# A change to a kernel

A Trainium2 kernel in raw Bass. Each change is traced through the code before it is run; then its result is given, and at the end why.

## The inputs

From the reference program:

~~~python
D_MODEL = 1024
BATCH = 1
SEQ = 256
DEPTH = 1
GDN_HEADS = 8
GDN_HEAD_DIM = 128
GDN_WIDTH = GDN_HEADS * GDN_HEAD_DIM
SSD_HEADS = 16
SSD_HEAD_DIM = 64
SSD_WIDTH = SSD_HEADS * SSD_HEAD_DIM
SSD_GROUPS = 2
SSD_STATE = 128
BC_WIDTH = SSD_GROUPS * SSD_STATE
MIX_WIDTH = GDN_WIDTH + SSD_WIDTH
CONV_K = 7
CHUNK = 64
N_EXPERTS = 16
EXPERT_FF = 512
EC_FACTOR = 2
EPS = 1e-6
DT_MIN = 1e-3
DT_MAX = 0.1
CONV_CH = 3 * GDN_WIDTH + SSD_WIDTH + 2 * BC_WIDTH
GATE_CH = GDN_WIDTH + SSD_WIDTH
SCALAR_CH = 4 * GDN_HEADS + 2 * SSD_HEADS
PROJ_OUT = CONV_CH + GATE_CH + SCALAR_CH
F32 = jnp.float32
DEPTH_2 = 2
BLOCK = 128
NEG = -1e30
MLA_HEADS = 8
MLA_Q_RANK = 256
MLA_KV_RANK = 128
MLA_NOPE = 64
MLA_ROPE = 32
MLA_V = 64
MLA_WIDTH = MLA_HEADS * MLA_V
ROPE_THETA = 10000.0
SWA_HEADS = 8
SWA_KV_HEADS = 2
SWA_GROUP = SWA_HEADS // SWA_KV_HEADS
SWA_HEAD_DIM = 64
SWA_WINDOW = 128
SWA_WIDTH = SWA_HEADS * SWA_HEAD_DIM
SWA_KV_WIDTH = SWA_KV_HEADS * SWA_HEAD_DIM
N_BRANCH = 3
def setup_inputs(seed=0):
    out = dict(first_inputs(seed))
    for name, value in second_inputs(seed + 1).items():
        if name != "x":
            out[name + "_2"] = value
    return out
def setup_inputs(seed=0):
    import zlib
    import numpy as np
    out = dict(_drawn_inputs(seed))
    spreads = {}
    factors = {'conv_b': 3.408,
     'gdn_norm_w': 4.728,
     'ssd_D': 5.606,
     'ssd_norm_w': 3.967,
     'norm2_w': 3.921,
     'b_ada_2': 2.773,
     'g_q_2': 8.0,
     'g_kv_2': 3.103,
     'sink_2': 28.578,
     'lam_k1_2': 8.0,
     'lam_k2_2': 19.842,
     'lam_q2_2': 2.817,
     'g_sub_2': 3.165}
    for name, (base, spread) in spreads.items():
        noise = np.random.default_rng([zlib.crc32(name.encode()), seed]).standard_normal(out[name].shape)
        drawn = base * np.exp(spread * noise) if base else spread * noise
        out[name] = __import__('jax').numpy.asarray(drawn.astype(out[name].dtype))
    for name, factor in factors.items():
        out[name] = (out[name] * factor).astype(out[name].dtype)
    return out
~~~

## The kernel

This version passes the check below. Parts that the changes do not touch are left out, as marked.

~~~python
import math
from contextlib import ExitStack
import concourse.bass as bass
from concourse import mybir
import numpy as np
P = 128
F32 = mybir.dt.float32
F32R = mybir.dt.float32r
ALU = mybir.AluOpType
ACT = mybir.ActivationFunctionType
AX_X = mybir.AxisListType.X
EPS = 1e-6
T = 256
TT = T // P
D = 1024
DK = D // P
GH, GD = 8, 128
# ... lines 18 to 20 left out
CONV_CH = 3 * GH * GD + SH * SP_ + 2 * SG * P
CT = CONV_CH // P
GATE_CH = GH * GD + SH * SP_
# ... lines 24 to 28 left out
MIX = GATE_CH
MT = MIX // P
# ... lines 31 to 46 left out
BLK = 4096
RING = 5
COLW = 512
HI = 2048
V_N1, V_N2, V_SSD, V_GDN, V_CB = 0, 8, 16, 24, 25
# ... lines 52 to 57 left out
MODS = 3 * DK
V_GSUB = V_BADA + L2 * MODS
V_C = V_GSUB + L2
class Steps:
    def __init__(self, sem, names):
        self.sem, self.names, self.n = sem, names.split(), 0
    def at(self, name, r=0):
        return r * len(self.names) + self.names.index(name) + 1
    def one(self, name):
        due = self.names[self.n % len(self.names)]
        assert due == name, (due, name)
        self.n += 1
        return 1
# ... lines 71 to 108 left out
def stream_plan():
    plan = [("w_in", 0, 0, DK, n * COLW, COLW) for n in range((CONV_CH + GATE_CH) // COLW)]
    for l in range(L2):
        plan += [("w_ada_2", l, 0, DK, n * COLW, COLW) for n in range(3 * D // COLW)]
    for k in range(0, MT, DK):
        plan += [("w_out", 0, k, DK, half * COLW, COLW) for half in range(2)]
    for g in range(NE // EG):
        for e in range(g * EG, (g + 1) * EG, 2):
            plan += [(w, (e, e + 1), k, DK // 2, 0, FF) for w in ("w_gate", "w_up") for k in (0, DK // 2)]
        for e in range(g * EG, (g + 1) * EG, 2):
            plan += [("w_down", (e, e + 1), k, FF // P // 2, 0, D) for k in (0, FF // P // 2)]
    for l in range(L2):
        for b in range(3):
            section = [("w_in_2", l, 0, DK, c0, n) for c0, n in SECTIONS[b]]
            plan += section if b == 0 else section[1:]
            gate = [("w_in_2", l, 0, DK, GATES0 + b * D + c * COLW, COLW) for c in range(2)]
            latent = [("w_uq_2", l, 0, RQ // P, 0, HM * QK_M), ("w_ukv_2", l, 0, RKV // P, 0, HM * (NOPE + VM))]
            plan += gate[0:1] + latent + gate[1:] if b == 0 else gate
            if b < 2:
                plan.append(("w_in_2", l, 0, DK, *SECTIONS[b + 1][0]))
            plan.append((("w_o_mla_2", "w_o_swa_2", "w_o_diff_2")[b], l, 0, BRANCH // P, 0, D))
        plan += [("w_out_2", l, 0, DK, half * COLW, COLW) for half in range(2)]
    return plan
# ... lines 132 to 135 left out
def hybrid_kernel(nc, A, out, scratch):
    plan = stream_plan()
    parts_of = [(n, i, -(-k * w // HI)) for n, (name, _, _, k, _, w) in enumerate(plan) if name in SPLIT
                for i in range(-(-k * w // HI))]
    n1, n2 = (next(n for n, block in enumerate(plan) if block[0] == name) for name in ("w_gate", "w_in_2"))
    slot = [n % 2 if n < n1 else RING if n == n1 + 5 else (n - n1 + (2 if n < n1 + 5 else 1)) % RING if n < n2 else (n - n2) % (RING - 1) for n in range(len(plan))]
    ctx = ExitStack()
    with ctx:
        def sem(name):
            return ctx.enter_context(nc.semaphore(name))
        def sb(name, *dims, where=None):
            return (where or ctx).enter_context(nc.sbuf_tensor(name, [P, *dims], F32))
        def twin(name, *dims, where=None):
            with ExitStack() as first:
                a = sb(name, *dims, where=first)
            return a, (where or ctx).enter_context(nc.sbuf_tensor(name + "_r", [P, *dims], F32R))
        bank = [ctx.enter_context(nc.psum_tensor(f"bank{i}", [P, 512], F32)) for i in range(8)]
        ring, ring_r = zip(*[twin(f"ring{i}", BLK) for i in range(RING - 1)])
        with ExitStack() as first:
# ... lines 155 to 160 stand in the diff
        xT, xT_r = twin("xT", DK, T)
        cols = sb("cols", 4 * P)
# ... lines 163 to 171 left out
        with ExitStack() as st:
# ... lines 173 to 192 left out
                ("halves_r", (TT, 2 * NSC)), ("gT_r", (TT, P)), ("hot_r", (NSC,))))
            bed = sb("bed", TT, 2 * GH, where=st)
# ... lines 195 to 201 stand in the diff
                wscal = sb("wscal", DK, SCAL, where=s2)
                acc = sb("acc", 4, T, where=s2)
# ... lines 204 to 209 left out
            free = cT[:, VT0:BT0, :].rearrange("p a n -> p (a n)")
            def tiles(lo, n):
                return free[:, lo * P:(lo + n) * P].rearrange("p (i n) -> p i n", i=n)
            def four(v, lo):
                return v[:, lo:lo + 4 * P].rearrange("p (i n) -> p i n", i=4)
            LT = ring[2][:].rearrange("p (h i n) -> p h i n", h=GH, i=4)
            qkd = ring[3][:].rearrange("p (h i n) -> p h i n", h=GH, i=4)
            nsq = [ring[3][:, i * 512:(i + 1) * 512] for i in range(8)]
            work4 = ring[RING - 1][:]
# ... lines 219 to 227 left out
            EE = [t.rearrange("p (d i) n -> p d (i n)", d=2) for t in (tiles(8, 8), ring[2][:, 0:1024].rearrange("p (i n) -> p i n", i=8))]
            W = [t.rearrange("p (j c) n -> p j c n", j=2) for t in (tiles(16, 4), ring[2][:, 1024:1536].rearrange("p (i n) -> p i n", i=4))]
            xw = [cT[:, KT0 + 2 * i:KT0 + 2 * i + 2, :].rearrange("p a n -> p (a n)") for i in range(4)]
            hst = [free[:, (24 + 4 * i) * P:(28 + 4 * i) * P] for i in range(2)]
# ... lines 232 to 238 stand in the diff
        bias = sb("bias", HS + HD, BIAS_W, where=post)
        ring += (bias[:].rearrange("p h n -> p (h n)"),)
# ... lines 241 to 243 left out
        with ExitStack() as st:
            xn2, xn2_r = twin("xn2", TT, D, where=st)
# ... lines 246 to 257 left out
            sel = w_hi_r[0][:, 0:TT * NE * CAP].rearrange("p (t n) -> p t n", t=TT)
# ... lines 259 to 271 left out
        with ExitStack() as st:
# ... lines 273 to 275 left out
            with ExitStack() as first:
                hp_r = first.enter_context(nc.sbuf_tensor("hp_r", [P, HI], F32R))
# ... lines 278 to 280 left out
            oT, oT_r = twin("oT", BRANCH // P, T, where=st)
# ... lines 282 to 289 left out
            with ExitStack() as first:
                hg_r = first.enter_context(nc.sbuf_tensor("hg_r", [P, HI], F32R))
# ... lines 292 to 312 left out
        landed = [sem(f"landed{i}") for i in range(RING + 1)]
# ... lines 314 to 327 left out
        def arrived(n):
            return 16 * sum(len(parts(plan[m])) for m in range(n + 1) if slot[m] == slot[n])
# ... lines 330 to 333 left out
        hi_done, lo_done = Steps(sem("hi_done"), "piece"), Steps(sem("lo_done"), "piece")
        hi_read = sem("hi_read")
        hi_home, home_of = [], {}
        for h, (n, i, m) in enumerate(parts_of):
            name, l, _, _, c0, w = plan[n]
# ... lines 339 to 346 left out
        homes = dict(w0=w_hi_r[0][:], w1=w_hi_r[1][:], q0=hq_r[:, 0, :], q1=hq_r[:, 1, :], g=hg_r[:], p=hp_r[:])
        def part_views(h):
            n, i, m = parts_of[h]
            nk, w = plan[n][3], plan[n][5]
            return [v[slot[n]][:, 0:nk * w].rearrange("p (k n) -> p k n", k=nk)[:, :, i * w // m:(i + 1) * w // m]
                    for v in (ring, ring_r)] + [homes[hi_home[h][0]][:, 0:nk * w // m].rearrange("p (k n) -> p k n", k=nk)]
        def piece(q):
            return [v[:, q % 2 * v.shape[1] // 2:(q % 2 + 1) * v.shape[1] // 2] for v in part_views(q // 2)]
        act_chain, dve_chain, pool_chain = sem("act_chain"), sem("dve_chain"), sem("pool_chain")
        front_pe = Steps(sem("front_pe"), "cols x0 x1 x2 x3 scal cs rows")
        front_act = Steps(sem("front_act"), "rms n0 n1 n2 n3 n4 n5 n6 n7 beta lnd eg ed")
        front_dve = Steps(sem("front_dve"), "cols xn0 xn1 g gc done halves rows")
# ... lines 359 to 366 left out
        gate_pe = Steps(sem("gate_pe"), "block")
        gate_act = Steps(sem("gate_act"), "block")
# ... lines 369 to 395 left out
        ada_pe = Steps(sem("ada_pe"), "rows cols")
        ada_act = Steps(sem("ada_act"), "rows")
        ada_dve = Steps(sem("ada_dve"), "cols")
        c_ready = sem("c_ready")
        mix_act = Steps(sem("mix_act"), "gdn ssd")
        mix_gdn, mix_ssd = Steps(sem("mix_gdn"), "mixed"), Steps(sem("mix_ssd"), "mixed")
# ... lines 402 to 407 stand in the diff
        N_MOE, N_ATT, N_BIAS = 1, 1 + 2 + 4, 2
        pre_pe = Steps(sem("pre_pe"), "table b0 b1 b2 b3 b4 b5 b6 b7 b8 b9 b10 b11 g0 g1 g2 g3")
# ... lines 410 to 412 left out
        rt_act = Steps(sem("rt_act"), "n0 n1 n2 rms exp hi0 hi1 affT")
# ... lines 414 to 426 left out
        ln_act = Steps(sem("ln_act"), "n0 n1 n2 n3")
# ... lines 428 to 449 left out
        def proj_jobs(b):
# ... lines 451 to 453 left out
            if b == 0:
                return [[("nat", 0, 512, t, [(cqkv[:, t, :], 0, 416, ACT.Copy, 1.0), (zb[:, t, 0:96], 416, 512, ACT.Silu, 1.0)]),
                         ("nat", 0, 416, t, [(zb[:, t, 96:512], 0, 416, ACT.Silu, 1.0)])] for t in range(TT)]
            if b == 1:
                return [[("T", i * 256, 256, None, [(flat(qbT[:, 2 * i:2 * i + 2, :]), 0, 512, ACT.Copy, DS ** -0.5)])
                         for i in range(2)],
                        [("T", 0, 128, None, [(kbT[:, 0, :], 0, 256, ACT.Copy, 1.0)]),
                         ("both", 0, 256, None, [(vb[:, t, :], 256 * t + 128, 256 * t + 256, ACT.Copy, 1.0) for t in range(TT)])],
                        [("nat", 0, 512, t, [(zb[:, t, :], 0, 512, ACT.Silu, 1.0)]) for t in range(TT)]]
            return [[("T", i * 256, 256, None, [(flat(dst[:, 2 * i:2 * i + 2, :]), 0, 512, ACT.Copy, s)]) for i in range(2)]
                    for dst, s in ((qcT, DD ** -0.5), (kcT, 1.0))] + \
                   [[("nat", 0, 512, t, [(vc[:, t, :], 0, 512, ACT.Copy, 1.0)]) for t in range(TT)]]
# ... lines 466 to 481 left out
        def conv_mine(pool):
            return [n for n in range(CT) if (n % 4 == 3 and n < CT - 1) == pool]
        def tap(n, j):
            c = V_CW + j // V_CW_TILE * P + j % V_CW_TILE * CT + n
            return cols[:, c:c + 1]
        block = ctx.enter_context(nc.Block())
        @block.sync
        def _(sp):
            sp.dma_start(xres[:], A["x"][0].rearrange("(t p) d -> p t d", p=P)).then_inc(load_x, 16)
            sp.dma_start(eye[:], A["tri"][:, 0, :]).then_inc(load_eye, 16)
            for i, (name, at, lo, n) in enumerate(ROW_LOADS):
                sp.dma_start(rows[at % P:at % P + n, at // P, :], A[name + "_rows"][lo:lo + n, :]).then_inc(load_rows, 16)
            sp.dma_start(wscal[:], A["w_in"][0].rearrange("(k p) n -> p k n", p=P)[:, :, PROJ - SCAL:PROJ]
                         ).then_inc(load_small, 16)
            for dst, name in ((brow, "dtb"), (arow, "alog"), (drow, "ssd_D")):
                lo = 0
                for part in (A[name] if isinstance(A[name], list) else [A[name]]):
                    n = part.shape[-1]
                    sp.dma_start(dst[:, lo:lo + n], part.to_broadcast([P, n])).then_inc(load_small, 16)
                    lo += n
            for n, (name, _, _, nk, _, w) in enumerate(plan):
                if slot[n] in slot[:n]:
# ... lines 504 to 509 stand in the diff
                        dst = dst.rearrange("p (k n) -> p k n", k=nk)
                    sp.dma_start(dst, src).then_inc(landed[slot[n]], 16)
                if n == 0:
                    sp.dma_start(tri[:], A["tri"]).then_inc(load_tri, 16)
                if n == 1:
                    for i in range(2):
                        sp.dma_start(w_r[:, :, i * NE:(i + 1) * NE], A["w_router"][0].rearrange("(k p) e -> p k e", p=P)
                                     ).then_inc(load_router, 16)
                    sp.dma_start(slots[:], A["slots"]).then_inc(load_router, 16)
                    sp.dma_start(n2_rows[:], A["norm2_w"][0].rearrange("(p k) -> p k", p=P)).then_inc(load_router, 16)
            sp.wait_ge(cmb_dve.sem, cmb_dve.at("done1"))
            for i in range(4):
                t, half = i // 2, i % 2
                sp.wait_ge(x_done, i + 1)
                sp.dma_start(out[0, t * P:(t + 1) * P, half * COLW:(half + 1) * COLW], xres[:, t, half * COLW:(half + 1) * COLW]
                             ).then_inc(stored, 16)
            sp.wait_ge(stored, 4 * 16)
        @block.tensor
        def _(pe):
            taken = [0]
            def take(name):
                n = taken[0]
                taken[0] += 1
                got, _, _, nk, _, w = plan[n]
                assert got == name, (got, name)
                nk *= len(parts(plan[n]))
                pe.wait_ge(landed[slot[n]], arrived(n))
                return ring[slot[n]][:, 0:nk * w].rearrange("p (k n) -> p k n", k=nk)
# ... lines 538 to 543 left out
            def take_split(name):
                n = taken[0]
                taken[0] += 1
                assert plan[n][0] == name and parts_of[part[0]][:2] == (n, 0), (plan[n], name)
                return parts_of[part[0]][2]
            def next_part():
# ... lines 550 to 552 left out
                _, lo, hi = part_views(h)
                return [hi, lo]
# ... lines 555 to 558 left out
            def mm(o, lhsT, rhs, start=True, stop=True):
                return release(nc.tensor.matmul(o, lhsT, rhs, start=start, stop=stop))
            def mm3(o, a, b, start, stop):
                mm(o, a[0], b[0], start, False)
                mm(o, a[0], b[1], False, False)
                return mm(o, a[1], b[0], False, stop)
# ... lines 565 to 570 left out
            last.then_inc(front_pe.sem, front_pe.one("cols"))
# ... lines 572 to 638 left out
            def kq_decay(h):
                if h == 0:
                    pe.wait_ge(conv_in.sem, CT)
# ... lines 642 to 658 left out
            def nat_bank(i):
                dst, t0, t, q = NAT[i]
                b = i % 4
                if i == 0:
                    pe.wait_ge(conv_out.sem, CT)
# ... lines 664 to 705 left out
            def ada_cols(n):
# ... lines 707 to 711 left out
                last.then_inc(ada_pe.sem, ada_pe.one("cols"))
# ... lines 713 to 724 left out
            for r in range(GH // 2):
# ... lines 726 to 764 left out
                for s in range(2):
# ... lines 766 to 769 left out
                    for i, (c, d) in enumerate(FIRST):
                        last = mm(q4(D_[s], i), Y[s][:, 2 * c + d, :], vnat[:, c, h * GD:(h + 1) * GD])
                    last.then_inc(p_.sem, p_.one("u"))
                for s in range(2):
# ... lines 774 to 776 left out
                    for i, (c, d) in enumerate(FIRST):
                        last = mm(q4(A_[s], i), knat[:, c, h * GD:(h + 1) * GD], LT[:, h, i, :])
                    last.then_inc(p_.sem, p_.one("S"))
                for s in range(2):
# ... lines 781 to 783 left out
                    for i, (c, d) in enumerate(SECOND):
                        last = mm(q4(B_[s], i), cT[:, KT0 + h, c * P:(c + 1) * P], LT[:, h, 2 + i, :])
                    last.then_inc(p_.sem, p_.one("K2"))
                    for i, (c, d) in enumerate(SECOND):
                        last = mm(q4(D_[s], i), cT[:, QT0 + h, c * P:(c + 1) * P], LT[:, h, 2 + i, :])
                    last.then_inc(p_.sem, p_.one("Q2"))
                for s in range(2):
# ... lines 791 to 793 left out
                    for i, (c, d) in enumerate(SECOND):
# ... lines 795 to 798 left out
                for s in range(2):
# ... lines 800 to 803 left out
                    for c, (f, w_) in enumerate(((0, 3), (2, 1))):
# ... lines 805 to 810 left out
            for gi in range(SG):
                for c in range(TT):
                    last = mm(q4(bank[0], 2 * gi + c), cT[:, BT0 + gi, c * P:(c + 1) * P], cT[:, CT0 + gi, c * P:(c + 1) * P])
            last.then_inc(ssdh_pe.sem, 1)
            def mix_transposes(i, b):
                if i == 0:
                    pe.wait_ge(mix_gdn.sem, 1)
# ... lines 818 to 825 stand in the diff
                last.then_inc(mixT_pe.sem, 1)
            for u in range(8):
                b = u % 2
# ... lines 829 to 834 left out
                else:
                    pe.wait_ge(ssds_act.sem, v + 1)
                    mm(bank[3][:], cT[:, CT0 + v // 2, (1 - sd) * P:(2 - sd) * P], hst[v % 2]
# ... lines 838 to 849 left out
                if u >= 4:
                    mix_transposes(u - 4, bank[0])
# ... lines 852 to 864 left out
                        pe.wait_ge(*((rt_act.sem, rt_act.at("n2")) if j == 0 else (rt_dve.sem, rt_dve.at("n3"))))
                    last = mm(bank[5][32 * j:32 * j + 32, 0:T], w_r[:, k, :], xT[:, k, :], half == 0, half == 1)
                return last
# ... lines 868 to 888 stand in the diff
            logit_sums(0)
            token_transposes(1)
            logit_sums(1).then_inc(rt_pe.sem, rt_pe.one("sums"))
# ... lines 892 to 1009 left out
            def job_bank(ahead=0):
                n = pj_pe.n + ahead
                _, j = branch_of(n)
# ... lines 1013 to 1146 left out
                            last.then_inc(tq_pe.sem, tq_pe.one("bank"))
# ... lines 1148 to 1220 left out
                        last.then_inc(ot_pe.sem, ot_pe.one("bank"))
# ... lines 1222 to 1238 left out
                        last.then_inc(ot_pe.sem, ot_pe.one("bank"))
# ... lines 1240 to 1265 left out
                        last.then_inc(yt_pe.sem, yt_pe.one("bank"))
# ... lines 1267 to 1285 left out
        def _(act):
# ... lines 1287 to 1291 left out
            def f(o, i, fn, scale=1.0, bias=0.0, **kw):
                return nc.scalar.activation(o, i, fn, scale=scale, bias=bias, **kw)
# ... lines 1294 to 1301 left out
            act.wait_ge(front_dve.sem, front_dve.at("cols"))
# ... lines 1303 to 1307 left out
            f(ccol[:], cols[:, V_C:V_C + DK], ACT.Silu).then_inc(c_ready, 1)
# ... lines 1309 to 1317 left out
            def conv_silu(n):
# ... lines 1319 to 1322 left out
                f(cT[:, n, :], acc[:, n % 4, :], ACT.Silu).then_inc(conv_out.sem, 1)
            def squares(i):
                act.wait_ge(conv_out.sem, 2 * i + 2)
                f(nsq[i], cT[:, 2 * i:2 * i + 2, :].rearrange("p a n -> p (a n)"), ACT.Square).then_inc(norm_sq.sem, 1)
            def inverse_norms(i0):
# ... lines 1328 to 1332 left out
                for i in range(i0, i0 + 4):
                    f(nsq[i], nsq[i], ACT.Exp, scale=-0.5).then_inc(norm_act.sem, 1)
            act.wait_ge(margins, 1)
            for n in range(CT):
# ... lines 1337 to 1344 left out
                f(acc[:, i, :], raw[:, i, 0:T], ACT.Identity, scale=cols[:, V_CW + n:V_CW + n + 1],
                  bias=cols[:, V_CB + n:V_CB + n + 1]).then_inc(conv_tap0.sem, 1)
# ... lines 1347 to 1363 left out
            def nat_copy(i):
# ... lines 1365 to 1370 left out
                f(o, v, ACT.Copy).then_inc(nat_out.sem, 1)
# ... lines 1372 to 1392 left out
            def delta_squares(r):
                for s in range(2):
                    h = 2 * r + s
                    act.wait_ge(gdn_dve[s].sem, gdn_dve[s].at("o", r))
                    for t in range(TT):
                        last = f(cT[:, h, t * P:(t + 1) * P], onat[:, t, h * GD:(h + 1) * GD], ACT.Square,
                                 accum_out=small[:, 8 + t * GH + h:9 + t * GH + h])
                return last
            for r in range(GH // 2):
# ... lines 1402 to 1406 left out
                def rows_out(n):
                    act.wait_ge(ada_pe.sem, ada_pe.at("rows", n))
                    f(ntmp[:, n % 2, :], bank[6][:], ACT.Copy).then_inc(ada_act.sem, ada_act.one("rows"))
                rows_out(3 * r)
                rows_out(3 * r + 1)
                for s, h, p_, d_, a_, o_ in each():
                    act.wait_ge(p_.sem, p_.at("X5", r))
                    f(X[s], bank[1 + 3 * s][:].rearrange("p (i n) -> p i n", i=4), ACT.Copy).then_inc(a_.sem, a_.one("X5"))
                rows_out(3 * r + 2)
                for s, h, p_, d_, a_, o_ in each():
                    act.wait_ge(p_.sem, p_.at("Y6", r))
                    f(Y[s], bank[2 + 3 * s][:].rearrange("p (i n) -> p i n", i=4), ACT.Copy).then_inc(a_.sem, a_.one("Y6"))
                for s, h, p_, d_, a_, o_ in each():
                    act.wait_ge(d_.sem, d_.at("us", r))
                    f(U[s][:, 0:2, :], bank[6 + s][:, 0:2 * P].rearrange("p (i n) -> p i n", i=2), ACT.Copy
                      ).then_inc(a_.sem, a_.one("u"))
                for s, h, p_, d_, a_, o_ in each():
                    act.wait_ge(p_.sem, p_.at("S", r))
                    f(LT[:, h, 2:4, :], bank[3 * s][:, 0:2 * P].rearrange("p (i n) -> p i n", i=2), ACT.Copy
                      ).then_inc(a_.sem, a_.one("S"))
                for s, h, p_, d_, a_, o_ in each():
                    act.wait_ge(p_.sem, p_.at("Q2", r))
                    for i, (c, d) in enumerate(((1, 0), (0, 1))):
                        last = f(QS[s][:, c, :], bank[6 + s][:, i * P:(i + 1) * P], ACT.Copy,
                                 scale=eg[:, c, d * GH + h:d * GH + h + 1])
                    last.then_inc(a_.sem, a_.one("Q2"))
            def ssd_exps(u):
# ... lines 1434 to 1436 left out
                for d in range(2):
                    for j in range(2):
                        for c in range(TT):
                            n, h = slice((2 * j + c) * P, (2 * j + c + 1) * P), d * SH + 2 * u + j
                            last = f(EE[u % 2][:, d, n], bank[1 + u % 2 + 3 * d][:, n], ACT.Exp, bias=lnd[:, c, h:h + 1])
                last.then_inc(ssd_exp.sem, ssd_exp.one("unit"))
            def state_copy(v):
                act.wait_ge(ssds_pe.sem, ssds_pe.at("h", v))
                f(hst[v % 2], bank[3][:], ACT.Copy).then_inc(ssds_act.sem, 1)
            ssd_exps(0)
            act.wait_ge(ssdh_pe.sem, 1)
            f(cbs.rearrange("p g n -> p (g n)"), bank[0][:], ACT.Copy).then_inc(ssdh_act.sem, ssdh_act.one("cb"))
# ... lines 1449 to 1452 left out
            link(f(r_, r_, ACT.Ln, scale=1.0 / GD, bias=EPS))
            f(r_, r_, ACT.Exp, scale=-0.5).then_inc(mix_act.sem, mix_act.one("gdn"))
            def mix_copy(i):
# ... lines 1456 to 1468 stand in the diff
                if u + 2 < 8:
                    ssd_exps(u + 2)
# ... lines 1471 to 1482 stand in the diff
                return f(xn2[:, t, half * COLW:(half + 1) * COLW], xres[:, t, half * COLW:(half + 1) * COLW], ACT.Square,
                         accum_out=small[:, q:q + 1])
            def token_copies(b):
                act.wait_ge(rt_pe.sem, rt_pe.at(f"x{b}"))
                for j in range(2):
                    k = 2 * b + j
                    last = f(xT[:, k, :], bank[b][:, j * T:(j + 1) * T], ACT.Copy, scale=cols[:, V_N2 + k:V_N2 + k + 1])
# ... lines 1490 to 1492 left out
            link(f(small[:, 4:6], small[:, 0:2], ACT.Identity, scale=1.0 / D, bias=EPS))
# ... lines 1494 to 1498 left out
            for t in range(TT):
                last = f(small[:, 6 + t:7 + t], small[:, 2 + t:3 + t], ACT.Ln, scale=1.0 / D, bias=small[:, 4 + t:5 + t])
            link(last)
            f(small[:, 6:8], small[:, 6:8], ACT.Exp, scale=-0.5).then_inc(rt_act.sem, rt_act.one("rms"))
            act.wait_ge(rt_act.sem, rt_act.at("rms"))
            def high_part(t):
                f(xn2[:, t, :], xres[:, t, :], ACT.Copy, scale=small[:, 6 + t:7 + t])
                f(xn2_hi[:, t, :], xres[:, t, :], ACT.Copy, scale=small[:, 6 + t:7 + t]).then_inc(rt_act.sem, rt_act.one(f"hi{t}"))
            act.wait_ge(rt_dve.sem, rt_dve.at("max"))
            for t in range(TT):
                last = f(aff[:, t, :], aff[:, t, :], ACT.Exp, scale=small[:, 6 + t:7 + t], accum_out=stat[:, 2 + t:3 + t])
# ... lines 1510 to 1513 left out
            f(affT[0:NE, :], bank[5][0:NE, 0:T], ACT.Copy).then_inc(rt_act.sem, rt_act.one("affT"))
            for k in range(DK):
                act.wait_ge(gat_pe.sem, k + 1)
                f(xsT[:, k, :], bank[4 + k % 4][:], ACT.Copy, scale=n2_rows[:, k:k + 1]).then_inc(gat_act.sem, 1)
            act.wait_ge(pre_dve.sem, pre_dve.at("lam"))
            f(lsum[:], lsum[:], ACT.Exp).then_inc(pre_act.sem, pre_act.one("lam"))
            def bias_out(h):
                act.wait_ge(pre_pe.sem, pre_pe.at(f"b{h}"))
                f(bias[:, h, :], bank[3 + 3 * (h % 2)][:, 0:BIAS_W], ACT.Copy).then_inc(pre_act.sem, pre_act.one(f"b{h}"))
            for gi in range(NE // EG):
# ... lines 1524 to 1534 left out
                f(hidT[:, gi % 2, :], bank[2][:], ACT.Copy).then_inc(ex_act.sem, ex_act.one("hT"))
# ... lines 1536 to 1539 left out
                f(ysb[gi][:, 512:1024], bank[5][:], ACT.Copy).then_inc(ex_act.sem, ex_act.one("y1"))
# ... lines 1541 to 1559 left out
            def ln_copies(l, t):
                for i in range(2):
                    act.wait_ge(ln_pe.sem, ln_pe.at(f"x{2 * t + i}", l))
                    for j in range(4):
                        k = 4 * i + j
                        last = f(xT[:, k, t * P:(t + 1) * P], bank[2 * t + i][:, j * P:(j + 1) * P], ACT.Identity,
                                 scale=s_col[:, l, k:k + 1], bias=modc[:, l * MODS + k:l * MODS + k + 1])
# ... lines 1567 to 1579 left out
            for l in range(L2):
                for b in range(3):
# ... lines 1582 to 1602 left out
                    if b == 0:
# ... lines 1604 to 1616 left out
                        for i in range(8):
                            act.wait_ge(tq_pe.sem, 8 * l + i + 1)
                            dst = qmT if i < 4 else kmT
                            f(dst[0:QK_M, 2 * (i % 4):2 * (i % 4) + 2, :], bank[i % 2][0:QK_M, :].rearrange("p (a n) -> p a n", a=2),
                              ACT.Copy).then_inc(tq_act.sem, tq_act.one("bank"))
                        if n_b:
                            act.wait_ge(bo_dve.sem, 4 * n_b)
                        for t in range(TT):
                            act.wait_ge(gt_pe.sem, groups(n_b) + t + 1)
                            f(gs[:, t, 0:512], bank[2 + t][:], ACT.Tanh, scale=0.5).then_inc(gt_act.sem, gt_act.one("group"))
# ... lines 1627 to 1638 left out
                    def heads_out(i):
# ... lines 1640 to 1644 left out
                        f(o, bank[4 + i][:].rearrange("p (a n) -> p a n", a=o.shape[1]), ACT.Copy,
                          scale=g_sub[:, l:l + 1] if b == 2 else 1.0).then_inc(ot_act.sem, ot_act.one("bank"))
# ... lines 1647 to 1657 left out
                    for it in range(UNITS + 1):
# ... lines 1659 to 1672 left out
                        if it >= 1:
# ... lines 1674 to 1678 left out
                            f(probT[:, u % 2, 0:w_], bank[2 + u % 2][:, 0:w_], ACT.Copy).then_inc(un_pT.sem, un_pT.one("unit"))
# ... lines 1680 to 1699 left out
                      ).then_inc(yt_act.sem, yt_act.one("bank"))
# ... lines 1701 to 1716 left out
        def _(dve):
# ... lines 1718 to 1722 left out
            def split_lo(h, most=99):
                for q in range(lo_done.n, min(2 * h + 2, 2 * len(parts_of), lo_done.n + most)):
                    raw_, lo, hi = piece(q)
                    dve.wait_ge(hi_done.sem, q + 1)
                    tt(lo, raw_, hi.bitcast(F32), ALU.subtract).then_inc(lo_done.sem, lo_done.one("piece"))
            def split(x, hi, lo, done, step):
                link(nc.vector.tensor_copy(hi, x))
                tt(lo, x, hi.bitcast(F32), ALU.subtract).then_inc(done.sem, done.one(step))
            def inverse(v):
                link(nc.vector.reciprocal(v, v))
            tt, ts, stt = nc.vector.tensor_tensor, nc.vector.tensor_scalar, nc.vector.scalar_tensor_tensor
# ... lines 1734 to 1736 left out
            dve.wait_ge(front_pe.sem, front_pe.at("cols"))
            for i, n in enumerate(ROWS_IN):
                last = nc.vector.tensor_copy(cols[:, i * P:i * P + n], bank[7][:, i * P:i * P + n])
            last.then_inc(front_dve.sem, front_dve.one("cols"))
# ... lines 1741 to 1761 left out
            tt(ed[:], cs[:, 2], gc[:], ALU.subtract).then_inc(front_dve.sem, front_dve.one("gc"))
# ... lines 1763 to 1770 left out
            tt(gl, gc[:], gh.bitcast(F32), ALU.subtract).then_inc(front_dve.sem, front_dve.one("halves"))
# ... lines 1772 to 1852 left out
            for r in range(GH // 2):
# ... lines 1854 to 1859 left out
                def ada_out(n):
                    dve.wait_ge(ada_pe.sem, ada_pe.at("cols", n))
                    nc.vector.tensor_copy(modc[:, 4 * n:4 * n + 4], bank[7][:, 0:4]).then_inc(ada_dve.sem, ada_dve.one("cols"))
# ... lines 1863 to 1880 left out
                for s, h, p_, d_, a_, o_ in each():
                    dve.wait_ge(p_.sem, p_.at("K2", r))
                    for i, (c, d) in enumerate(((1, 0), (0, 1))):
                        last = stt(out=R[s][:, i, :], in0=bank[1 + 3 * s][:, i * P:(i + 1) * P],
# ... lines 1885 to 1900 left out
                dve.wait_ge(ssd_y_pe.sem, ssd_y_pe.at("y", u))
                tt(yv, yv, bank[6 + u % 2][:, 0:TT * 2 * SP_].rearrange("p (c n) -> p c n", c=TT), ALU.add
                   ).then_inc(ssdo_dve.sem, ssdo_dve.one("unit"))
# ... lines 1904 to 1909 stand in the diff
                if u >= 2:
                    dve.wait_ge(ssd_y_pe.sem, ssd_y_pe.at("y", u - 2))
# ... lines 1912 to 1918 left out
                if u % 2:
                    v = u // 2
                    gi, c2 = v // 2, 1 - v % 2
                    col = 2 * GH + v % 2 * SH + gi * 8
                    dve.wait_ge(ssds_pe.sem, ssds_pe.at("y", v))
# ... lines 1924 to 1930 stand in the diff
                yv = ynat[:, 1 - v % 2, v // 2 * 512:(v // 2 + 1) * 512]
                last = tt(yv, yv, yint[v][:], ALU.add)
            link(last)
            sq = cT[:, KT0:KT0 + DK, :].rearrange("p (c a) n -> p c (a n)", c=TT)
            gv = gates[:, :, MIX // 2:MIX]
            w = MIX // 2 // SG
            link(tt(ynat, ynat, gv, ALU.mult))
            link(tt(sq, ynat, ynat, ALU.mult))
# ... lines 1939 to 1949 stand in the diff
                half, t = q // 2, q % 2
                dve.wait_ge(out_pe.sem, q + 1)
# ... lines 1952 to 1954 left out
            for j in range(2):
                k = 6 + j
                last = ts(xT[:, k, :], bank[3][:, j * T:(j + 1) * T], cols[:, V_N2 + k:V_N2 + k + 1], None, ALU.mult)
# ... lines 1958 to 1965 left out
            tt(aff[:], lg, stat[:, 0:2].unsqueeze(2).to_broadcast(te), ALU.subtract).then_inc(rt_dve.sem, rt_dve.one("max"))
# ... lines 1967 to 2001 left out
            link(tt(modc[:], modc[:], cols[:, V_BADA:V_BADA + L2 * MODS], ALU.add))
            dve.wait_ge(pre_act.sem, pre_act.at("lam"))
            link(tt(nlam[:], lsum[:, 1], lsum[:, 0], ALU.subtract))
# ... lines 2005 to 2077 left out
            for l in range(L2):
# ... lines 2079 to 2186 left out
                        ins.then_inc(os_dve.sem, os_dve.one("bank"))
# ... lines 2188 to 2217 left out
                for i in range(4):
# ... lines 2219 to 2221 left out
                    stt(out=xT_r[:, k, n], in0=bank[i][:].rearrange("p (a n) -> p a n", a=4), scalar=0.5,
                        in1=xT_hi[:, k, n].bitcast(F32), op0=ALU.mult, op1=ALU.subtract).then_inc(xs_dve.sem, xs_dve.one(f"y{i}"))
# ... lines 2224 to 2229 left out
                        dve.wait_ge(w2_act.sem, w2_act.at(("half", "rms")[half] + str(t), l))
# ... lines 2231 to 2252 left out
        def _(pool):
# ... lines 2254 to 2319 left out
                gv = gates[:, c, 0:MIX // 2]
                return nc.gpsimd.tensor_tensor(gv, gv, onat[:, c], ALU.mult)
            skip_term(0)
# ... lines 2323 to 2328 stand in the diff
            for i, n in enumerate(("q1", "q2", "k1", "k2")):
                pool.dma_start(lam[:, i], A[f"lam_{n}_2"].unsqueeze(0).to_broadcast([P, L2, DD])).then_inc(load_att, 16)
            for t in range(TT):
                pool.wait_ge(rt_act.sem, rt_act.at(f"hi{t}"))
                nc.gpsimd.tensor_tensor(xn2_r[:, t, :], xn2[:, t, :], xn2_hi[:, t, :].bitcast(F32), ALU.subtract
                                        ).then_inc(rt_pool.sem, rt_pool.one(f"lo{t}"))
# ... lines 2335 to 2347 left out
            for q in range(2 * len(parts_of)):
                n = parts_of[q // 2][0]
                raw_, _, hi = piece(q)
                if q % 2 == 0:
                    pool.wait_ge(landed[slot[n]], arrived(n))
# ... lines 2353 to 2355 left out
                    elif home == "q0":
                        pool.wait_ge(*block_free(max(m for m in range(n2) if slot[m] == RING - 1)))
                    if plan[n][0] == "w_out_2" and home == "q0" or home == "p":
                        pool.wait_ge(un_V.sem, 8 * (3 * plan[n][1] + (3 if home == "q0" else 0)))
                    if home == "g":
                        pool.wait_ge(bo_dve.sem, 12 * plan[n][1])
                nc.gpsimd.tensor_copy(hi, raw_).then_inc(hi_done.sem, hi_done.one("piece"))
_INS = ["x", "norm1_w", "w_in", "conv_w", "conv_b", "gdn_A_log", "gdn_dt_bias", "gdn_norm_w", "ssd_A_log",
        "ssd_dt_bias", "ssd_D", "ssd_norm_w", "w_out", "norm2_w", "w_router", "w_gate", "w_up", "w_down",
# ... lines 2365 to 2390 left out
~~~

## The check

Each version is built for the chip and then run in the instruction-level simulator with its race detector on. The run must end, and the outputs must be finite and agree with the reference within bounds. A version can fail by a data race, a semaphore race, a deadlock, NaN or inf, wrong values, a read of memory that it has not written, or a refusal by the build. The simulator fills memory that was never written with NaN and refuses most reads of bytes that still belong to an earlier tile.

## Change 1, to the kernel above

~~~diff
--- before.py
+++ after.py
@@ -155,6 +155,7 @@
             ring += (sb(f"ring{RING - 1}", BLK, where=first),)
         with ExitStack() as first:
             hq_r = first.enter_context(nc.sbuf_tensor("hq_r", [P, 2, HI], F32R))
+        wo_home = [hq_r[:, i // 2, i % 2 * HI // 2:(i % 2 + 1) * HI // 2].rearrange("p (k n) -> p k n", k=2) for i in range(4)]
         qkT = sb("qkT", 2 * HM, T)
         w_hi, w_hi_r = zip(*[twin(f"w_hi{i}", HI) for i in range(2)])
         xres = sb("xres", TT, D)
@@ -195,7 +196,7 @@
             dted = sb("dted", TT, NSC, where=st)
             ntmp = sb("ntmp", 2, 512, where=st)
             late_all = sb("late", 4, 512, where=st)
-            cT = sb("cT", CT, T, where=st)
+            cT, cT_r = twin("cT", CT, T, where=st)
             late = [late_all[:, i, :] for i in range(4)]
             with ExitStack() as s2:
                 rows = sb("rows", 4, P, where=s2)
@@ -232,7 +233,8 @@
             yint = late
             onat = knat
             ynat = vnat
-            mixT = cT[:, 0:MT, :]
+            mixT_r = cT_r[:, 0:MT, :]
+            mixT_hi = [v[:].rearrange("p (k n) -> p k n", n=T) for v in w_hi_r]
         post = ctx.enter_context(ExitStack())
         rot = sb("rot", TT, ROPE, where=post)
         g_post = sb("g_post", L2, D, where=post)
@@ -402,6 +404,12 @@
         mix_sums = Steps(sem("mix_sums"), "ssd")
         mixT_pe = Steps(sem("mixT_pe"), "bank")
         mixT_act = Steps(sem("mixT_act"), "bank")
+        mixT_dve = Steps(sem("mixT_dve"), "bank")
+        wo_first, wo_hi, wo_lo, wo_read = Steps(sem("wo_first"), "piece"), Steps(sem("wo_hi"), "piece"), Steps(sem("wo_lo"), "piece"), sem("wo_read")
+        n_out = next(n for n, block in enumerate(plan) if block[0] == "w_out")
+        def wo_piece(q):
+            n, at = n_out + q // 4, q % 4 * HI // 2
+            return [v[slot[n]][:, at:at + HI // 2].rearrange("p (k n) -> p k n", k=2) for v in (ring, ring_r)] + [wo_home[q % 4]]
         out_pe = Steps(sem("out_pe"), "q")
         out_dve = Steps(sem("out_dve"), "q")
         load_moe, load_att, load_router, load_bias = sem("load_moe"), sem("load_att"), sem("load_router"), sem("load_bias")
@@ -504,6 +512,8 @@
                     sp.wait_ge(*block_free(max(m for m in range(n) if slot[m] == slot[n])))
                 if n == n1:
                     sp.wait_ge(mix_ssd.sem, 1)
+                if n >= n1 and slot[n] == RING - 1 and RING - 1 not in slot[n1:n]:
+                    sp.wait_ge(out_pe.sem, 4)
                 for i, src in enumerate(parts(plan[n])):
                     dst = ring[slot[n]][:, i * nk * w:(i + 1) * nk * w]
                     if not isinstance(plan[n][1], tuple):
@@ -818,8 +828,8 @@
                     pe.wait_ge(ssdh_act.sem, 1)
                 if i == 4:
                     pe.wait_ge(mix_ssd.sem, 1)
-                if i:
-                    pe.wait_ge(mixT_act.sem, i if i < 4 else max(4, i - 3))
+                if 0 < i < 5:
+                    pe.wait_ge(mixT_dve.sem, min(i, 4))
                 for j in range(4):
                     m, t = 2 * i + j // 2, j % 2
                     last = tr(q4(b, j), gates[:, t, m * P:(m + 1) * P])
@@ -868,21 +878,29 @@
             pe.wait_ge(ssdo_dve.sem, 8)
             pe.wait_ge(ssdy_dve.sem, 4)
             for k8 in range(2):
-                if k8:
-                    for i in range(4, 8):
-                        mix_transposes(i, bank[i % 4])
-                pe.wait_ge(mixT_act.sem, 4 * k8 + 4)
                 for half in range(2):
-                    w = take("w_out")
-                    for t in range(TT):
-                        if k8 and half and t:
+                    take("w_out")
+                    for j in range(4):
+                        q = 8 * k8 + 4 * half + j
+                        if q == 6:
+                            for i in range(4, 8):
+                                mix_transposes(i, bank[i % 4])
+                        if q == 14:
                             token_transposes(0)
-                        for k in range(DK):
-                            m = DK * k8 + k
-                            last = mm(bank[4 + 2 * half + t][:], mixT[:, m, t * P:(t + 1) * P], w[:, k, :],
-                                      m == 0, m == MT - 1)
-                        if k8:
-                            last.then_inc(out_pe.sem, out_pe.one("q"))
+                        if half == 0:
+                            pe.wait_ge(mixT_dve.sem, 4 * k8 + j + 1)
+                        pe.wait_ge(wo_lo.sem, q + 1)
+                        _, w_lo, w_high = wo_piece(q)
+                        for t in range(TT):
+                            for k in range(2):
+                                m = DK * k8 + 2 * j + k
+                                tokens = slice(t * P, (t + 1) * P)
+                                last = mm3(bank[4 + 2 * half + t][:], (mixT_hi[k8][:, 2 * j + k, tokens], mixT_r[:, m, tokens]),
+                                           (w_high[:, k, :], w_lo[:, k, :]), m == 0, m == MT - 1)
+                            if k8 and j == 3:
+                                last.then_inc(out_pe.sem, out_pe.one("q"))
+                        if k8 == 0 or j < 3:
+                            last.then_inc(wo_read, 1)
                     block_read()
             pe.wait_ge(load_router, 64)
             pe.wait_ge(rt_act.sem, rt_act.at("n1"))
@@ -1456,13 +1474,18 @@
                 act.wait_ge(mixT_pe.sem, i + 1)
                 b = bank[i % 4 if i >= 4 else 0]
                 if i < 4:
-                    f(mixT[:, 2 * i:2 * i + 2, :], b[:].rearrange("p (a n) -> p a n", a=2), ACT.Copy,
-                      scale=cols[:, V_GDN:V_GDN + 1]).then_inc(mixT_act.sem, 1)
+                    last = f(mixT_hi[0][:, 2 * i:2 * i + 2, :], b[:].rearrange("p (a n) -> p a n", a=2), ACT.Copy,
+                             scale=cols[:, V_GDN:V_GDN + 1])
                 else:
                     for j in range(2):
                         v = V_SSD + 2 * (i - 4) + j
-                        last = f(mixT[:, 2 * i + j, :], b[:, j * T:(j + 1) * T], ACT.Copy, scale=cols[:, v:v + 1])
-                    last.then_inc(mixT_act.sem, 1)
+                        last = f(mixT_hi[1][:, 2 * (i - 4) + j, :], b[:, j * T:(j + 1) * T], ACT.Copy, scale=cols[:, v:v + 1])
+                last.then_inc(mixT_act.sem, 1)
+            def out_high(q):
+                act.wait_ge(landed[slot[n_out + q // 4]], arrived(n_out + q // 4))
+                act.wait_ge(wo_read, q - 3)
+                raw_, _, hi = wo_piece(q)
+                f(hi, raw_, ACT.Copy).then_inc(wo_hi.sem, wo_hi.one("piece"))
             for u in range(8):
                 if u and u % 2 == 0:
                     state_copy(u // 2)
@@ -1471,12 +1494,18 @@
                 if u >= 5:
                     mix_copy(u - 5)
             mix_copy(3)
+            out_high(4)
             act.wait_ge(mix_sums.sem, 1)
             r_ = small[:, 24:24 + TT * SG]
             link(f(r_, r_, ACT.Ln, scale=SG / (MIX // 2), bias=EPS))
             f(r_, r_, ACT.Exp, scale=-0.5).then_inc(mix_act.sem, mix_act.one("ssd"))
+            out_high(5)
+            out_high(6)
+            out_high(7)
             for i in range(4, 8):
                 mix_copy(i)
+            for q in range(8, 16):
+                out_high(q)
             def token_squares(q):
                 half, t = q // 2, q % 2
                 act.wait_ge(out_dve.sem, q + 1)
@@ -1904,6 +1933,23 @@
             def ssd_sum(u):
                 dve.wait_ge(ssd_exp.sem, u + 1)
                 tt(EE[u % 2][:, 0], EE[u % 2][:, 0], EE[u % 2][:, 1], ALU.add).then_inc(ssd_sum_dve.sem, ssd_sum_dve.one("unit"))
+            def mix_low(i):
+                dve.wait_ge(mixT_act.sem, i + 1)
+                b = bank[i % 4 if i >= 4 else 0]
+                if i < 4:
+                    last = stt(out=mixT_r[:, 2 * i:2 * i + 2, :], in0=b[:].rearrange("p (a n) -> p a n", a=2),
+                               scalar=cols[:, V_GDN:V_GDN + 1], in1=mixT_hi[0][:, 2 * i:2 * i + 2, :].bitcast(F32),
+                               op0=ALU.mult, op1=ALU.subtract)
+                else:
+                    for j in range(2):
+                        v = V_SSD + 2 * (i - 4) + j
+                        last = stt(out=mixT_r[:, 2 * i + j, :], in0=b[:, j * T:(j + 1) * T], scalar=cols[:, v:v + 1],
+                                   in1=mixT_hi[1][:, 2 * (i - 4) + j, :].bitcast(F32), op0=ALU.mult, op1=ALU.subtract)
+                last.then_inc(mixT_dve.sem, mixT_dve.one("bank"))
+            def out_low(q):
+                raw_, lo, hi = wo_piece(q)
+                dve.wait_ge(*((wo_first.sem, q + 1) if q < 4 else (wo_hi.sem, q - 3)))
+                tt(lo, raw_, hi.bitcast(F32), ALU.subtract).then_inc(wo_lo.sem, wo_lo.one("piece"))
             ssd_sum(0)
             dve.wait_ge(ssdh_act.sem, 1)
             for u in range(8):
@@ -1924,7 +1970,14 @@
                     tt(yint[v][:].rearrange("p (h n) -> p h n", h=8), bank[3][:].rearrange("p (h n) -> p h n", h=8),
                        eg[:, c2, col:col + 8].unsqueeze(2).to_broadcast([P, 8, SP_]), ALU.mult
                        ).then_inc(ssdy_dve.sem, ssdy_dve.one("state"))
+                if u in (3, 5):
+                    out_low(u // 4)
+                if u >= 5:
+                    mix_low(u - 5)
             ssd_out(7)
+            mix_low(3)
+            out_low(2)
+            out_low(3)
             dve.wait_ge(ssdo_dve.sem, 8)
             dve.wait_ge(ssdy_dve.sem, 4)
             for v in range(4):
@@ -1939,11 +1992,19 @@
             r_ = small[:, 24:24 + TT * SG]
             nc.vector.tensor_reduce(r_, sq.rearrange("p c (h n) -> p (c h) n", h=SG), AX_X, ALU.add
                                     ).then_inc(mix_sums.sem, mix_sums.one("ssd"))
+            out_low(4)
             dve.wait_ge(mix_act.sem, mix_act.at("ssd"))
             for c in range(TT):
                 last = tt(gv[:, c].rearrange("p (h n) -> p h n", h=SG), ynat[:, c].rearrange("p (h n) -> p h n", h=SG),
                           r_[:, c * SG:(c + 1) * SG].unsqueeze(2).to_broadcast([P, SG, w]), ALU.mult)
             last.then_inc(mix_ssd.sem, mix_ssd.one("mixed"))
+            out_low(5)
+            out_low(6)
+            out_low(7)
+            for i in range(4, 8):
+                mix_low(i)
+            for q in range(8, 16):
+                out_low(q)
             nc.vector.tensor_reduce(same, eye[:].rearrange("p (j e) -> p e j", j=4)[:, 0:NE, :], AX_X, ALU.add
                                     ).then_inc(rt_dve.sem, rt_dve.one("same"))
             for q in range(4):
@@ -2323,6 +2384,10 @@
             skip_term(1)
             norm_delta(0)
             norm_delta(1).then_inc(mix_gdn.sem, mix_gdn.one("mixed"))
+            pool.wait_ge(landed[slot[n_out]], arrived(n_out))
+            for q in range(4):
+                raw_, _, hi = wo_piece(q)
+                nc.gpsimd.tensor_copy(hi, raw_).then_inc(wo_first.sem, wo_first.one("piece"))
             pool.wait_ge(out_dve.sem, 4)
             pool.dma_start(rel_c, A["att"][:, 64:]).then_inc(load_bias, 16)
             pool.dma_start(relb[0:BUCKETS, :], A["rel_bias_2"]).then_inc(load_bias, 16)
~~~

### Trace

**1. Hunks, in order.**
- `wo_home`: four [P,2,512] F32R views of `hq_r`, which is allocated where `ring[4]` was and is later followed there by `qkT`.
- `cT` becomes a twin `cT, cT_r`. `mixT` becomes `mixT_r` (tiles 0..15), and `mixT_hi` is two [P,8,256] views of `w_hi_r`.
- New semaphores: `mixT_dve`, `wo_first`, `wo_hi`, `wo_lo`, `wo_read`. `wo_piece(q)` is new.
- sync: the first expert block in slot 4 waits for `out_pe` 4.
- PE: transposes wait on `mixT_dve`; `w_out` products become `mm3` into banks 4..7, over 16 pieces.
- ACT: `mix_copy` writes `mixT_hi`; `out_high(4..15)` is added.
- DVE: `mix_low(0..7)` and `out_low(0..15)` are added.
- Pool: copies the high parts of pieces 0..3.

**2. Indices.** `CONV_CH` = 4608 and `GATE_CH` = 2048 give 13 `w_in` blocks; twelve `w_ada_2` blocks follow. So `n_out` = 25, slots are 1,0,1,0, and `n1` = 29. With `q = 8*k8 + 4*half + j`, `q // 4` = 2·k8+half, which is the plan's order (k outer, half inner). `at` = j·1024 selects rows 2j and 2j+1 of 512 columns. For q=13, the block is 28, at=1024 and the home is 1. The stationary side is `mixT_hi[1][:, 2+k]` with m = 8+2+k, matching `mixT_r[:, m]`. `HI // 2` = 1024 = 2×512. The indices agree.

**3. Accumulation.** `start` is true only at m==0, once per bank 4+2·half+t, and only on the first product of `mm3`. `stop` comes at m==15. Each bank holds one group, so the zero-region rule of the Trainium skill's "PSUM — Partial Sum Buffer" is not strained. The earlier SSD use of banks 4..7 is closed by `pe.wait_ge(ssdo_dve.sem, 8)` and the waits before it. All four operands are F32R, written by ACT, DVE or Pool through F32R views.

**4. Does a home get overwritten early?** `out_high(q)` waits `wo_read >= q-3`. PE increments for q=0..10 and 12..14, not for 11 or 15. q=4 needs 1 (q0 read). q=8 needs 5 (q4). q=14 needs 11 (q10). q=15 needs 12, yet only 11 exist after q10, and q11 adds none. The twelfth comes from q12, whose matmuls follow q11's. The Trainium skill's "TensorE: Matmul & The Clock Gate" has matmuls start and complete in program order, so q11 has been read. q12 needs `wo_lo` 13, which depends on `out_high(12)` and `out_low(12)` only, both ahead of 15. There is neither an overwrite nor a cycle.
DVE's own read of the home, in `out_low(q-4)`, precedes `wo_lo`, hence PE's read, hence `wo_read`.

**5. In-place low part.** `tt(lo, raw_, hi.bitcast(F32), ALU.subtract)` reads and writes the same ring bytes at equal positions. It waits on `wo_first` q+1 or `wo_hi` q-3. For q=4 that is 1, the first ACT piece; for q=15 it is 12, the last of twelve. PE waits `wo_lo` q+1. The raw bytes for pieces 0..3 reached Pool through `landed[1]`, and ACT waits `landed` for blocks 26..28. Block 27 reuses slot 1 only after `block_free` of 25, which `block_read()` signals after q3. The body of that helper is left out, but its call stays once per block.

**6. Is `hq_r` free when Pool writes?** `work4 = ring[RING - 1][:]` is GDN scratch. Pool's copies follow `norm_delta(1)`. That uses the statistic signalled as `mix_act` "gdn", computed after `delta_squares` waited for `gdn_dve` "o". The wait inside `norm_delta` and the exact tenants of `work4` are left out. Printed SSD tenants are elsewhere: `EE`, `W` in `tiles` and `ring[2]`, `hst` in `free`, `xw` in `cT`. The location of `cbs` is not printed.
On the far side, block n1+2 takes slot (2+2)%5 = 4. The guard `sp.wait_ge(out_pe.sem, 4)` fires there, and q15's last matmul supplies the fourth count. Blocks n1 and n1+1 do not need it.

**7. `mixT_r` and `mixT_hi` bytes.** `mix_low(i)` for i<4 writes tiles 2i, 2i+1, where ACT's `delta_squares` wrote scratch. `dve.wait_ge(mixT_act.sem, i + 1)` orders that. For i>=4 it writes tiles 8..15, formerly `xw` and `sq`. The reduction reading `sq` precedes `mix_act` "ssd", which DVE waits for before going on. `mixT_hi[0]` is written first at ACT u=5; any earlier use of `w_hi` is in omitted lines. The later tenant `sel` belongs to routing, after the logits and thus after q15.

**8. Bank 0.** PE transposes i, ACT copies and increments `mixT_act`, DVE reads and increments `mixT_dve`, PE waits `min(i, 4)` for i=1..4. ACT and DVE therefore never read bank 0 together. Transposes 5..7 go to banks 1..3 without a wait of their own, but the i=4 wait and `mix_ssd` precede them and the SSD readers are done. `token_transposes(0)` at q==14 finds `mixT_dve` 8 already awaited by q11.

**9. Cycle in the u loop?** PE at u=5 runs `mix_transposes(1)`, needing `mixT_dve` 1. DVE gives it at the end of its u=5 body, after its own unit work, and needs `mix_copy(0)`, which ACT issues at u=5 after `ssd_exps(7)`. The old code already made PE wait for that same ACT copy. DVE's u=5 state wait (v=2) is for products printed ahead of the transposes. At u=3 DVE waits `wo_first` 1; Pool's skip terms feed the sums that start earlier, so no printed line makes Pool wait on a later DVE unit.

**10. Cycle after the loop?** DVE: `mix_low(3)` (ACT's `mix_copy(3)` precedes `out_high(4)`), then `out_low(2)`, `out_low(3)`. PE can then finish q0..q3. DVE sends `mix_sums` before `out_low(4)`. ACT does `out_high(4)` with `wo_read` 1, then the sums. `mix_ssd` precedes `out_low(5)`. PE does q4, q5, then all transposes at q==6, needing only `mix_ssd` and `mixT_dve` 4. ACT's `out_high(7)` needs `wo_read` 4, then come the copies. q8 needs `out_high(8)`: `wo_read` 5 and block 27, both available.

**11. The moved token transposes.** They now run when `out_pe` is 2. They use columns of half 0, that is `out_dve` 2. DVE reaches those adds after `out_low(15)`, which needs q12 only, already issued. A body that waited for `out_dve` 3 would hang, since q15 is still ahead; that line is left out. By the data, `xT` tiles 0 and 1 come from columns 0..255, so 2 suffices.

**12. Values.** high = round(scale·b), low = scale·b − high, and the same for the weights; dropping low·low is the `mm3` idiom. The scales match copy for copy: `V_GDN` for i<4 and `V_SSD + 2*(i-4) + j` otherwise. `stt` has one PSUM input, as VectorE requires.

**13. Weighing.** No fault follows from the printed lines. The riskiest new access is the reuse of a home by `out_high(15)`, closed by the in-order matmuls behind the twelfth `wo_read`. Next is Pool's early write to `hq_r`, resting on the GDN chain and on unprinted tenants. The forecast is a pass, with the remaining risk in `work4`, `w_hi` and the token-transpose wait.

Verdict before the run: it passes the check (chance of passing: 84 in 100).

### Result

The version passed the check.

## Why change 1 passed

A near version failed with a semaphore race:

~~~text
SemaphoreRace: Activation (I-7657) increments semaphore 180:wo_hi from 4 to 5 and is not ordered after DVE (I-9305)'s wait for it >= 3, which can be met by Pool (I-11027) (incremented it to 3) and also by this update: on hardware the wait may pass after either.
~~~

From that version to this one:

~~~diff
--- before.py
+++ after.py
@@ -406,5 +406,5 @@
         mixT_act = Steps(sem("mixT_act"), "bank")
         mixT_dve = Steps(sem("mixT_dve"), "bank")
-        wo_hi, wo_lo, wo_read = Steps(sem("wo_hi"), "piece"), Steps(sem("wo_lo"), "piece"), sem("wo_read")
+        wo_first, wo_hi, wo_lo, wo_read = Steps(sem("wo_first"), "piece"), Steps(sem("wo_hi"), "piece"), Steps(sem("wo_lo"), "piece"), sem("wo_read")
         n_out = next(n for n, block in enumerate(plan) if block[0] == "w_out")
         def wo_piece(q):
@@ -1949,5 +1949,5 @@
             def out_low(q):
                 raw_, lo, hi = wo_piece(q)
-                dve.wait_ge(wo_hi.sem, q + 1)
+                dve.wait_ge(*((wo_first.sem, q + 1) if q < 4 else (wo_hi.sem, q - 3)))
                 tt(lo, raw_, hi.bitcast(F32), ALU.subtract).then_inc(wo_lo.sem, wo_lo.one("piece"))
             ssd_sum(0)
@@ -2388,5 +2388,5 @@
             for q in range(4):
                 raw_, _, hi = wo_piece(q)
-                nc.gpsimd.tensor_copy(hi, raw_).then_inc(wo_hi.sem, wo_hi.one("piece"))
+                nc.gpsimd.tensor_copy(hi, raw_).then_inc(wo_first.sem, wo_first.one("piece"))
             pool.wait_ge(out_dve.sem, 4)
             pool.dma_start(rel_c, A["att"][:, 64:]).then_inc(load_bias, 16)
~~~

The easiest place to break is the hand-over of high parts to DVE, because two engines make them: Pool copies pieces 0..3 and ACT copies pieces 4..15. Nothing orders ACT's first copy after Pool's last. `out_high(4)` waits for its block and for `wo_read` 1, which PE gives after q0. PE reaches q0 after its wait for `ssdo_dve` 8, which DVE gives in `ssd_out(7)`, behind `out_low(0)` and `out_low(1)` but ahead of `out_low(2)`. That orders ACT's first copy after Pool's first two pieces only.

In the near version both engines incremented `wo_hi`, and `out_low(2)` waited for it to reach 3. The message names that wait, Pool's increment to 3 and ACT's from 4 to 5. ACT's count could stand in for a Pool piece not yet copied, and DVE would then subtract a stale home.

The line that prevents this is `dve.wait_ge(*((wo_first.sem, q + 1) if q < 4 else (wo_hi.sem, q - 3)))`. Pool now counts `wo_first` 1..4 and ACT counts `wo_hi` 1..12, so each threshold has one incrementing engine, in piece order. The deciding rule, that a wait must not be one that an unordered increment can also meet, comes from the message. Such a stale read on the chip was not run.

The trace in hindsight. The forecast was right. Step 5 decided it by recounting the `wo_first` and `wo_hi` thresholds, but it never asked why there are two semaphores, and step 13 does not list this hand-over among its risks.

Step 11 is likely too narrow. `xT` tiles 0 and 1 do come from columns 0..255, but the step takes them to be all that the call needs. Four banks of two tiles are filled and the printed calls are `token_transposes(0)` and `token_transposes(1)`, so call 0 likely covers tiles 0..3, columns 0..511. That is still half 0, so `out_dve` 2 suffices.

Steps 6, 7, 9 and 11 rested partly on left-out lines. In the simulator the pass settles the doubts on `work4`, earlier `w_hi` use and the token-transpose wait. The counts in steps 2, 4 and 10 hold.

To carry over. When a change lets two engines produce numbered pieces for one consumer, check whether the second engine's increments are ordered after the waits meant for the first, or after the increments that those waits count. If they are ordered after neither, one cure, taken here, is to give each engine its own semaphore with thresholds recounted from its first piece.
